# A change to a kernel

A Trainium2 kernel in Tile. Each change is traced through the code before it is run; then its result is given, and at the end why.

## The inputs

From the reference program:

~~~python
D_MODEL = 1024
BATCH = 1
SEQ = 512
DEPTH = 1
D_MIX = D_MODEL
MLSTM_WIDTH = D_MIX // 2
MLSTM_HEADS = 4
MLSTM_HEAD_DIM = MLSTM_WIDTH // MLSTM_HEADS
MLSTM_CHUNK = 64
CONV_WIDTH = 4
POOL_WIDTH = D_MIX - MLSTM_WIDTH
POOL_WINDOWS = (2, 4, 8, 16)
POOL_GROUPS = len(POOL_WINDOWS)
POOL_GROUP_DIM = POOL_WIDTH // POOL_GROUPS
N_IN = 4 * MLSTM_WIDTH + 2 * MLSTM_HEADS + POOL_WIDTH
N_EXPERTS = 32
TOP_K = 4
D_FF = D_MODEL
SWIGLU_LIMIT = 7.0
SWIGLU_ALPHA = 1.702
EXPERT_BLOCK = 128
EPS = 1e-5
CHUNK = 64
N_HEADS_SB = 8
HEAD_DIM_SB = 64
D_SB = N_HEADS_SB * HEAD_DIM_SB
N_GROUPS_SGU = 8
GROUP_DIM_SGU = 64
D_SGU = N_GROUPS_SGU * GROUP_DIM_SGU
SGU_CHUNK = 128
Q_BLOCK = 128
EPS_2 = 1e-6
IN_WIDTHS = (D_SB, D_SB, D_SB, D_SB, D_SGU, D_SGU, D_SGU, D_MODEL, D_MODEL)
D_IN = 4 * D_SB + 3 * D_SGU + 2 * D_MODEL
_drawn_inputs = setup_inputs
def setup_inputs(seed=0):
    out = dict(first_inputs(seed))
    for name, value in second_inputs(seed + 1).items():
        if name != "x":
            out[name + "_2"] = value
    return out
def setup_inputs(seed=0):
    import zlib
    import numpy as np
    out = dict(_drawn_inputs(seed))
    spreads = {}
    factors = {'ig_b': 200.0,
     'b_gate': 8.0,
     'b_up': 8.0,
     'b_down': 8.0,
     'sgu_ln_g_2': 3.307,
     'sgu_ln_b_2': 3.27,
     'b_spatial_2': 2.928}
    for name, (base, spread) in spreads.items():
        noise = np.random.default_rng([zlib.crc32(name.encode()), seed]).standard_normal(out[name].shape)
        drawn = base * np.exp(spread * noise) if base else spread * noise
        out[name] = __import__('jax').numpy.asarray(drawn.astype(out[name].dtype))
    for name, factor in factors.items():
        out[name] = (out[name] * factor).astype(out[name].dtype)
    return out
~~~

## The kernel

This version passes the check below. Parts that the changes do not touch are left out, as marked.

~~~python
import math
from contextlib import ExitStack
import concourse.bass as bass
import concourse.tile as tile
from concourse import mybir
F32 = mybir.dt.float32
F32R = mybir.dt.float32r
BF = mybir.dt.bfloat16
I32 = mybir.dt.int32
U32 = mybir.dt.uint32
AF = mybir.ActivationFunctionType
OP = mybir.AluOpType
X = mybir.AxisListType.X
S, D, P = 512, 1024, 128
NTC = S // P
KD = D // P
H1 = 4
H2, DH2 = 8, 64
NE, TOPK = 32, 4
C = 112
DW, FW = 9, 11
NR = 2
DE, DE2 = 5, 4
IN_ORDER = {mybir.EngineType.DVE, mybir.EngineType.Activation, mybir.EngineType.SP}
LAG = 2
N8, N4 = 17, 14
FILL = [[(0, 2), (0, 3)], [(1, 0)], [(1, 1), (1, 2)], [(1, 3)], [(0, 0), (0, 1)]]
ALL = slice(None)
def f32(ap):
    return ap.bitcast(F32)
def sl(pair, *idx):
    return pair[0][idx], pair[1][idx]
def row(ap, n):
    return bass.AP(tensor=ap.tensor, offset=ap.offset, ap=[[0, P], [1, n]])
class K:
    def __init__(self, tc, ctx, a):
        self.tc, self.nc, self.a = tc, tc.nc, a
        nc = self.nc
        self.c = c = ctx.enter_context(tc.tile_pool(name="consts", bufs=1))
        self.w = ctx.enter_context(tc.tile_pool(name="work", bufs=1))
        self.ps = ctx.enter_context(tc.tile_pool(name="psum", bufs=1, space=bass.MemoryType.PSUM))
        dr = ctx.enter_context(tc.tile_pool(name="dram", bufs=1, space=bass.MemoryType.DRAM))
        self.h2d = dr.tile([S, D], F32, name="h2d")
        self.x1d = dr.tile([S + C, D], F32, name="x1d")
        self.y1d = dr.tile([S, D], F32, name="y1d")
        self.half = None
        self.fixed, self.ready = None, []
        self.specs, self.loaded, self.used, self.depth = [], [], 0, 2
        self.stop = math.inf
        jp = c.tile([P, P], I32, name="jp")
        nc.gpsimd.iota(jp, pattern=[[1, P]], base=0, channel_multiplier=-1)
        self.jp = jp
        self.ident = c.tile([P, P], F32, name="ident")
        nc.vector.tensor_scalar(self.ident, jp, 0.0, None, op0=OP.is_equal)
        self.neghalf, self.one, self.zero, self.eps = (c.tile([P, 1], F32, name=n) for n in ("neghalf", "one", "zero", "eps"))
        for t, v in ((self.neghalf, -0.5), (self.one, 1.0), (self.zero, 0.0), (self.eps, 1e-5)):
            nc.vector.memset(t, v)
        self.posm = c.tile([P, NTC, NE], F32, name="posm")
        self.entry = c.tile([P, NTC, NE, 5], BF, name="entry")
        self.most = c.tile([P, 1], F32, name="most")
    def b8(self, name, shape=(P, 4, S), dt=F32):
        if self.fixed:
            return self.fixed[name]
        return self.w.tile(list(shape), dt, name=name, tag="b8", bufs=N8)
    def b4(self, name, shape=(P, D), dt=F32):
        if self.fixed:
            return self.fixed[name]
        return self.w.tile(list(shape), dt, name=name, tag="b4", bufs=N4)
    def tmp(self, name, shape=(P, S), dt=F32):
        return self.b4(name, shape, dt)
    def bank2(self, name, shape=(P, 2, S)):
        if self.fixed:
            return self.fixed[name]
        return self.ps.tile(list(shape), F32, name=name, tag="A", bufs=3)
    def bank(self, name, shape=(P, S)):
        if self.fixed:
            t = self.fixed["bank"]
            return t if len(shape) == 2 else t.rearrange("p (a b) -> p a b", b=shape[2])
        return self.ps.tile(list(shape), F32, name=name, tag="B", bufs=2)
    def mm_bank(self):
        if self.half is None:
            self.half = self.bank2("mm")
            return self.half[:, 0]
        t, self.half = self.half[:, 1], None
        return t
    def small(self, name, shape, dt=F32, bufs=1):
        return self.c.tile(list(shape), dt, name=name, tag=name, bufs=bufs)
    def fetch(self, n):
        while len(self.loaded) < min(self.used + n, len(self.specs), self.stop):
            src = self.specs[len(self.loaded)]
            t = self.b8("wr", (P, 2048))
            n_ = src.shape[1] * src.shape[2]
            self.onsync = self.nc.sync.dma_start(t[:, :n_].rearrange("p (a b) -> p a b", a=src.shape[1]), src)
            self.loaded.append((t, n_))
    def split(self, t, n, later=None):
        hi, lo = self.b8("wh", (P, 2048), F32R), self.b8("wl", (P, 2048), F32R)
        self.nc.scalar.copy(hi[:, :n], t[:, :n])
        def low():
            self.nc.vector.tensor_tensor(lo[:, :n], t[:, :n], f32(hi[:, :n]), op=OP.subtract)
        if later is None:
            low()
        else:
            later.append(low)
        return hi, lo
    def next_w(self, later=None):
        if self.ready:
            self.fetch(self.depth)
            return self.ready.pop(0)
        self.fetch(1)
        t, n = self.loaded[self.used]
        self.loaded[self.used] = None
        r = self.split(t, n, later)
        self.used += 1
        self.fetch(self.depth)
        return r
    def wblock(self, ntile=2, ncol=512):
        out = []
        for _ in range(ntile):
            hi, lo = self.next_w()
            out += [(hi[:, o:o + ncol], lo[:, o:o + ncol]) for o in range(0, 2048, ncol)]
        return out
    def hilo(self, src, hi, lo):
        self.nc.scalar.copy(hi, src)
        return self.nc.vector.tensor_tensor(lo, src, f32(hi), op=OP.subtract)
    def mm3(self, ps, l, r, start, stop):
        mm = self.nc.tensor.matmul
        mm(ps, l[0], r[0], start=start, stop=False)
        mm(ps, l[1], r[0], start=False, stop=False)
        mm(ps, l[0], r[1], start=False, stop=stop)
    def rstd(self, ss, scale, eps, n=1):
        m, r = self.small("ms%d" % n, [P, n], bufs=2), self.small("rs%d" % n, [P, n], bufs=2)
        self.nc.gpsimd.tensor_scalar(m, ss, scale, eps, op0=OP.mult, op1=OP.add)
        e = self.neghalf if n == 1 else self.neghalf.to_broadcast([P, n])
        self.nc.gpsimd.tensor_tensor(r, m, e, op=OP.pow)
        return r
    def norm(self, h, x, junk, eps, g):
        ss = self.small("ss", [P, 1], bufs=4)
        sq = self.nc.scalar.activation(junk, x, AF.Square, accum_out=ss)
        return sq, self.nc.vector.scalar_tensor_tensor(h, x, self.rstd(ss, 1.0 / D, eps), g, op0=OP.mult, op1=OP.mult)
    def transposes(self, src, use):
        n = src.shape[0]
        for k0 in range(0, src.shape[1] // P, 4):
            pt = self.bank("tp", (P, 4, P))[:, :, :n]
            for i in range(4):
                self.nc.tensor.transpose(pt[:, i], src[:, (k0 + i) * P:(k0 + i + 1) * P], self.ident[:n, :n])
            use(k0, pt)
    def new_hT(self):
        self.hT = [(self.b8("hTh", dt=F32R), self.b8("hTl", dt=F32R)) for _ in range(2)]
    def hT_chunk(self, h, c):
        s = slice(c * P, (c + 1) * P)
        def use(k0, pt):
            self.ondve = self.hilo(pt, *sl(self.hT[k0 // 4], ALL, ALL, s))
        self.transposes(h, use)
    def hT_at(self, kk, s=ALL):
        return sl(self.hT[kk // 4], ALL, kk % 4, s)
    def proj_T(self, w, m):
        p = self.mm_bank()
        for kk in range(KD):
            self.mm3(p, sl(w[kk], ALL, slice(m * P, (m + 1) * P)), self.hT_at(kk), kk == 0, kk == KD - 1)
        return p
    def proj_N(self, w, c, order=range(KD), p=None):
        p = self.mm_bank() if p is None else p
        for i, kk in enumerate(order):
            self.mm3(p, self.hT_at(kk, slice(c * P, (c + 1) * P)), w[i], i == 0, i == KD - 1)
        return p
def weight_order(a):
    def cols(w, c0, n=512):
        kt = min(2048 // n, w.shape[0] // P)
        return [w[r:r + kt * P, c0:c0 + n].rearrange("(a p) c -> p a c", p=P) for r in range(0, w.shape[0], kt * P)]
    def rows(w):
        return [w[r:r + 2 * P].rearrange("(a p) c -> p a c", p=P) for r in range(0, D, 2 * P)]
# ... lines 172 to 189 left out
def front(k):
# ... lines 191 to 193 left out
    xt = [k.b4("xt%d" % c) for c in range(NTC)]
    g1, junk, v = k.b4("g1"), k.b4("junk"), k.b8("v", (P, NTC, H1, P + 1))
    nc.gpsimd.memset(v[:, :, :, P:], 1.0)
    k.new_hT()
    later, wv, ps = [], [], {}
    def weights():
        hi, lo = k.next_w(later)
        wv.extend((hi[:, o:o + S], lo[:, o:o + S]) for o in range(0, 2048, S))
    def product(c, i):
        if i == 0:
            ps[c] = k.mm_bank()
        for n, (l, r) in enumerate(((0, 0), (1, 0), (0, 1))):
            for kk in range(4 * i, 4 * i + 4):
                nc.tensor.matmul(ps[c], k.hT_at(kk, slice(c * P, (c + 1) * P))[l], wv[kk][r],
                                 start=(n == 0 and kk == 0), stop=(n == 2 and kk == KD - 1))
        if i == 1:
            nc.scalar.copy(v[:, c, :, :P], ps[c].rearrange("p (h d) -> p h d", h=H1))
    def normed(c):
        k.norm(xt[c], xt[c], junk, 1e-5, g1)
    with tc.manual_schedule(engines=IN_ORDER | {mybir.EngineType.PE}):
        nc.sync.dma_start(xt[0], x[0])
        nc.sync.dma_start(g1, row(a["norm1_g"], D))
        k.fetch(1)
        nc.sync.dma_start(xt[1], x[1])
        k.fetch(2)
        for c in (2, 3):
            nc.sync.dma_start(xt[c], x[c])
        normed(0)
        weights()
# ... lines 223 to 246 left out
    ins = nc.scalar.activation(gsb[:8], pg[:8], AF.Identity, bias=gb8)
# ... lines 248 to 253 left out
    M, em = Mem[:, 0], Mem[:, 1]
    with tc.issue_after(ins.ins):
        pre = nc.scalar.preload_act_table_set("natural_log_exp_and_others")
    nc.scalar.activation(b, z, AF.Abs)
    with tc.issue_after(pre.ins):
        nc.scalar.activation(b, b, AF.Exp, scale=-1.0)
    nc.scalar.activation(b, b, AF.Ln, bias=1.0)
    nc.vector.scalar_tensor_tensor(z, z, 0.0, b, op0=OP.min, op1=OP.subtract)
    nc.vector.tensor_tensor_scan(b, k.one.to_broadcast([P, S]), z, 0.0, op0=OP.mult, op1=OP.add)
    nc.vector.tensor_tensor(G, G, b, op=OP.subtract)
    nc.vector.tensor_tensor_scan(M, G, k.zero.to_broadcast([P, S]), 0.0, op0=OP.max, op1=OP.max)
    nc.vector.tensor_tensor(em, b, M, op=OP.add)
    ins = nc.scalar.activation(em, em, AF.Exp, scale=-1.0)
# ... lines 267 to 269 left out
    def conv(p, blk):
        raw, acc = k.tmp("craw"), k.tmp("cacc")
        nc.scalar.copy(raw, p)
        nc.vector.tensor_scalar(acc, raw, cw[:, blk, 3:4], None, op0=OP.mult)
        for j in (2, 1, 0):
            d = 3 - j
            nc.vector.scalar_tensor_tensor(acc[:, d:], raw[:, :S - d], cw[:, blk, j:j + 1], acc[:, d:], op0=OP.mult, op1=OP.add)
        return acc
    def silu(acc, scale, out):
        sg = k.tmp("csg")
        with tc.issue_after(ins.ins):
            last = nc.scalar.activation(sg, acc, AF.Sigmoid)
        nc.vector.scalar_tensor_tensor(out, acc, scale, sg, op0=OP.mult, op1=OP.mult)
        return last
    kT, qT = k.b8("kT"), k.b8("qT")
    prev = None
    for i in range(8):
# ... lines 287 to 289 left out
        if prev:
            silu(*prev)
        prev = (acc, 128.0 ** -0.5, kT[:, i]) if i < 4 else (acc, 1.0, qT[:, i - 4])
    last = silu(*prev)
    later = k.small("later", [P, P])
# ... lines 295 to 301 left out
    nc.gpsimd.dma_start(hng, row(a["head_norm_g"], S))
    pooled, so = k.b8("pooled"), k.b8("so")
    def pool(g):
        if g == 0:
# ... lines 306 to 320 left out
    def out_gate(c):
        if c == 0:
            k.fw = k.wblock()
        p = k.proj_N(k.fw, c)
        if c < 2:
            nc.scalar.copy(so[:, c], p)
        else:
            with tc.issue_after(last.ins):
                nc.scalar.activation(so[:, c], p, AF.Sigmoid)
    nm = k.b8("nm")
    rs = k.small("rr", [P, H1, NTC])
    with tc.issue_after(last.ins):
        pre = nc.scalar.preload_act_table_set("natural_log_exp_and_others")
    def maxima(h):
        mm = k.b4("Mbd", (P, 2, S))
        Mb, Md = mm[:, 0], mm[:, 1].rearrange("p (c t) -> p c t", t=P)
        i1 = nc.gpsimd.partition_broadcast(Mb, M[32 * h:32 * h + 1, :])
        return Mb, Md, i1, nc.vector.tensor_tensor(Md, Mb.rearrange("p (c t) -> p c t", t=P), later[:, None, :].to_broadcast([P, 4, P]), op=OP.add)
    def weights(h, mm):
        Mb, Md = mm
        Es = []
        for j in range(NTC):
# ... lines 343 to 345 left out
            E = t[:, o:o + n]
            o += n
            Es.append(E)
            with tc.issue_after(pre.ins):
                ins = nc.scalar.activation(E[:, :P], Md[:, j], AF.Exp, bias=Gc[:, j, h:h + 1], scale=-1.0)
                if n > P:
                    ins = nc.scalar.activation(E[:, P:], Mb[:, j * P + P:], AF.Exp, bias=Gc[:, j, h:h + 1], scale=-1.0)
        return Es, ins
    *mm, onpool, ondve = maxima(0)
    for f, i in FILL[H1]:
        (pool, out_gate)[f](i)
    Es, last = weights(0, mm)
    for h in range(H1):
        if h + 1 < H1:
            *mm, onpool, ondve = maxima(h + 1)
        pn = k.bank2("pn")
        pn = pn[:, :, :2 * (P + 1)].rearrange("p a (b w) -> p a b w", b=2)
        for j in range(NTC):
            n0 = j * P
            pS, E = k.bank("pS")[:, :S - n0], Es[j]
            nc.tensor.matmul(pS, kT[:, h, n0:n0 + P], qT[:, h, n0:], start=True, stop=True)
            nc.vector.tensor_tensor(E, pS, E, op=OP.mult)
            for c in range(j, NTC):
                nc.tensor.matmul(pn[:, c // 2, c % 2], E[:, (c - j) * P:(c - j + 1) * P], v[:, j, h],
                                 start=(j == 0 and c % 2 == 0), stop=(j == c), skip_group_check=True)
        if h + 1 < H1:
            Es, last = weights(h + 1, mm)
        R, mu, ss = (k.small(n_, [P, NTC], bufs=2) for n_ in ("R", "hmu", "hss"))
        R4, den = R.rearrange("p (a b) -> p a b", a=2), pn[:, :, :, P]
        nc.scalar.activation(R4, den, AF.Abs)
# ... lines 376 to 393 left out
    for g in range(4):
        p = k.mm_bank()
        nc.tensor.matmul(p, pw[:, g], pooled[:, g], start=True, stop=True)
        yp = k.tmp("yp")
        nc.scalar.activation(yp, p, AF.Copy, scale=psc[:, g:g + 1])
        k.hilo(yp, *k.hT_at(4 + g))
    with tc.issue_after(last.ins):
        nc.scalar.activation(so[:, :2], so[:, :2], AF.Sigmoid)
    for c in range(NTC):
# ... lines 403 to 407 left out
    x1 = [k.b4("x1%d" % c) for c in range(NTC)]
    g2, g2c, br, wr = k.b4("g2"), k.small("g2c", [P, KD]), k.small("br", [P, NE]), k.small("wrt", [P, KD, NE])
    with tc.issue_after(onpool.ins), tc.issue_after(ondve.ins):
        for c in range(NTC):
            nc.gpsimd.dma_start(x1[c], x[c])
        nc.gpsimd.dma_start(g2, row(a["norm2_g"], D))
        nc.gpsimd.dma_start(g2c, a["norm2_c"])
        nc.gpsimd.dma_start(wr, a["w_router"].rearrange("(k p) e -> p k e", p=P))
        nc.gpsimd.dma_start(br, row(a["b_router"], NE))
        nc.vector.tensor_tensor(wr, wr, g2c[:, :, None].to_broadcast([P, KD, NE]), op=OP.mult)
        biases(k)
    r = Routes(k)
    k.xgs = [k.b4("xg%d" % i) for i in range(2)]
    with tc.issue_after(onpool.ins):
        for t in k.xgs:
            nc.gpsimd.memset(t, 0.0)
        zero = nc.gpsimd.dma_start(k.x1d[S:], k.xgs[0][:C])
    k.depth = DW
    lg0, ss = r.lg, k.small("ssr", [P, NTC, 3])
    for i in range(2):
# ... lines 428 to 430 left out
        for c in range(NTC):
            nc.vector.tensor_tensor(x1[c][:, cols], k.proj_N(w, c, order), x1[c][:, cols], op=OP.add)
            y = k.b4("h2")
            nc.scalar.activation(y[:, cols], x1[c][:, cols], AF.Square, scale=D ** -0.5, accum_out=ss[:, c, i:i + 1])
            for o in range(i + 1 if i else 0):
                half = slice(512 * o, 512 * (o + 1))
                nc.vector.tensor_tensor(y[:, half], x1[c][:, half], g2[:, half], op=OP.mult)
            ht = k.tmp("ht", (P, 4, P))
            k.transposes(x1[c][:, cols], lambda _, pt: nc.scalar.copy(ht, pt))
            pl = k.bank("plg")
            for kk in range(4):
                nc.tensor.matmul(pl[:, :NE], ht[:, kk], wr[:, 4 * i + kk], start=(kk == 0), stop=(kk == 3))
            if i == 0:
                nc.vector.tensor_copy(lg0[:, c], pl[:, :NE])
                with tc.issue_after(zero.ins):
                    nc.gpsimd.tensor_scalar(ss[:, c, :1], ss[:, c, :1], 1e-5, None, op0=OP.add)
                continue
# ... lines 448 to 452 left out
            nc.vector.scalar_tensor_tensor(lg0[:, c], lg0[:, c], rs, br, op0=OP.mult, op1=OP.add)
            k.onact = nc.scalar.activation(y, y, AF.Copy, scale=rs)
            sent = nc.scalar.dma_start(k.h2d[c * P:(c + 1) * P, :], y)
            if c == NTC - 1:
                with tc.issue_after(sent.ins):
                    nc.scalar.dma_start(k.x1d[c * P:(c + 1) * P, :], x1[c])
            r.chunk(c, pl, rs)
    k.routes = r
def biases(k):
    nc, a = k.nc, k.a
# ... lines 463 to 477 left out
class Routes:
# ... lines 479 to 482 left out
        k.slots = k.small("slots", [P, C])
# ... lines 484 to 497 left out
    def chunk(self, c, p, r):
# ... lines 499 to 507 left out
        for cc in range(c + 1):
            nc.tensor.matmul(pp[:, :NE], self.tri if cc == c else self.ones, self.mb[:, cc], start=(cc == 0), stop=(cc == c))
        nc.vector.scalar_tensor_tensor(k.posm[:, c], pp[:, :NE], 1.0, self.mb[:, c], op0=OP.add, op1=OP.mult)
        for e in range(2):
# ... lines 512 to 514 left out
    def gates(self):
        k, nc = self.k, self.k.nc
        T = NTC
        gs, gd, rem = k.small("gs", [P, T]), k.small("gd", [P, T, NE]), k.small("rem", [P, T, NE])
        nc.vector.tensor_tensor(gd, self.lg, self.v8[:, :, 0:1].to_broadcast([P, T, NE]), op=OP.subtract)
        nc.scalar.activation(gd, gd, AF.Exp)
        nc.vector.tensor_tensor(gd, gd, self.mb, op=OP.mult)
        nc.vector.tensor_reduce(gs, gd, axis=X, op=OP.add)
        nc.vector.reciprocal(gs, gs)
        nc.vector.tensor_tensor(gd, gd, gs[:, :, None].to_broadcast([P, T, NE]), op=OP.mult)
        parts = [k.entry[:, :, :, i] for i in (2, 3, 4)]
        nc.vector.tensor_copy(parts[0], gd)
        nc.vector.tensor_tensor(rem, gd, parts[0], op=OP.subtract)
        nc.vector.tensor_copy(parts[1], rem)
        nc.vector.tensor_tensor(rem, rem, parts[1], op=OP.subtract)
        nc.vector.tensor_copy(parts[2], rem)
        pt = k.bank("ptot")
        for c in range(T):
            nc.tensor.matmul(pt[:, :NE], self.ones, self.mb[:, c], start=(c == 0), stop=(c == T - 1))
        nc.vector.tensor_reduce(k.most, pt[:, :NE], axis=X, op=OP.max)
def words(k, out, places):
    k.nc.vector.tensor_scalar(out, places, -1.0, k.row1, op0=OP.mult, op1=OP.add)
def rows_of(k, tok, ti, tf):
    placed = k.nc.vector.tensor_scalar(ti, tok, k.spare[:C], None, op0=OP.add)
    k.nc.vector.tensor_scalar(tf, tok, k.spare[:C], None, op0=OP.add)
    return placed
def at_slots(k, places):
    shp = [P, NTC, C]
    return k.slots[:, None, :].to_broadcast(shp), places[:, :, None].to_broadcast(shp)
def lists(k, places, entries, name):
    nc, n = k.nc, places.shape[2]
    pt = k.bank("pl")
    for e in range(n):
        if n == 1:
            oh = k.routes.first[:, :, 0]
        else:
            if e % 4 == 0:
                oh4 = k.b4("oh4", (P, 4, NTC, C), BF)
            oh = oh4[:, e % 4]
        nc.vector.tensor_tensor(oh, *at_slots(k, places[:, :, e]), op=OP.is_equal)
        for c in range(NTC):
            nc.tensor.matmul(pt[:C, 8 * e:8 * e + 5], oh[:, c], entries[:, c, e], start=(c == 0), stop=(c == NTC - 1))
    L = pt[:C, :8 * n].rearrange("p (e w) -> p e w", w=8)
    tok = k.small("tok" + name, [P, n], bufs=2)[:C]
    nc.vector.tensor_reduce(tok, L[:, :, :2], axis=X, op=OP.add)
    ti, tf, ga = (k.small(t + name, [P, n], dt, bufs=2)[:C] for t, dt in (("ti", I32), ("tf", F32), ("ga", F32)))
    rows_of(k, tok, ti, tf)
    nc.vector.tensor_reduce(ga, L[:, :, 2:5], axis=X, op=OP.add)
    return [(ti[:, e:e + 1], ga[:, e:e + 1], tf[:, e:e + 1]) for e in range(n)]
def first_rows(k):
    nc, pt = k.nc, k.bank("pl")
    for e in range(2):
        for c in range(NTC):
            for i in range(2):
                nc.tensor.matmul(pt[:C, e:e + 1], k.routes.first[:, c, e], k.entry[:, c, e, i:i + 1],
                                 start=(c + i == 0), stop=(c + i == NTC))
    ti, tf = k.small("ti2", [P, 2], I32)[:C], k.small("tf2", [P, 2])[:C]
    return ti, tf, rows_of(k, pt[:C, :2], ti, tf)
def first_gates(k):
    nc, pt = k.nc, k.bank("pl")
    for e in range(2):
        for c in range(NTC):
            nc.tensor.matmul(pt[:C, 4 * e:4 * e + 3], k.routes.first[:, c, e], k.entry[:, c, e, 2:], start=(c == 0), stop=(c == NTC - 1))
    ga = k.small("ga2", [P, 2])[:C]
    nc.vector.tensor_reduce(ga, pt[:C, :8].rearrange("p (e w) -> p e w", w=4)[:, :, :3], axis=X, op=OP.add)
    return ga
def moe(k):
    nc, tc, a = k.nc, k.tc, k.a
    xgs = k.xgs
    def gather(xg, rows):
        nc.gpsimd.indirect_dma_start(out=xg[:C], out_offset=None, in_=k.h2d,
                                     in_offset=bass.IndirectOffsetOnAxis(ap=rows, axis=0),
                                     bounds_check=S - 1, oob_is_err=False)
    def add_rows(y, rows):
        nc.gpsimd.indirect_dma_start(out=k.x1d, out_offset=bass.IndirectOffsetOnAxis(ap=rows, axis=0),
                                     in_=y[:C], in_offset=None, bounds_check=S + C - 1, oob_is_err=False, compute_op=OP.add)
    info = {}
    def listed(e0, n):
        es = slice(e0, e0 + n)
        info.update(zip(range(e0, e0 + n), lists(k, k.posm[:, :, es], k.entry[:, :, es], str(n))))
    ti, tf, placed = first_rows(k)
    for e in range(2):
        gather(xgs[e], ti[:, e:e + 1])
    k.fetch(FW)
    k.depth = 9
    bias, sel, self_ = k.bias, k.sel, k.self_
    def parts_T(src, name):
        hl = k.b4(name + "h", (P, KD, C), F32R), k.b4(name + "l", (P, KD, C), F32R)
        def use(k0, pt):
            k.ondve = k.hilo(pt, *sl(hl, ALL, slice(k0, k0 + 4)))
        k.transposes(src[:C], use)
        return hl
    def product(xT, b, one_of, get, steps=()):
        steps = iter(steps)
        p = k.bank2("pe")
        for i in range(2):
            nc.tensor.matmul(p[:C, i], one_of.to_broadcast([64, C]), b[:, i * 512:(i + 1) * 512], start=True, stop=False)
        hi, o = None, 0
        for kk in range(KD):
            if hi is None or o == hi.shape[1]:
                (hi, lo), o = get(), 0
            xh, xl = xT[0][:, kk], xT[1][:, kk]
            for n_, (l, r) in enumerate(((xh, hi), (xh, lo), (xl, hi))):
                for j in range(2):
                    nc.tensor.matmul(p[:C, j], l, r[:, o + j * 512:o + (j + 1) * 512], start=False, stop=(kk == KD - 1 and n_ == 2))
            o += D
            if o == hi.shape[1]:
                next(steps, None)
        return p[:C].rearrange("p a b -> p (a b)")
    lim = 7.0 / (1.0 + math.exp(-1.702 * 7.0))
    def gate(xT, one_of, get):
        p = product(xT, bias[0], one_of, get)
        sg = k.b4("sg")[:C]
        nc.scalar.activation(sg, p, AF.Sigmoid, scale=1.702)
        nc.vector.tensor_tensor(sg, p, sg, op=OP.mult)
        return sg
    def up(sg, xT, one_of, get):
        p = product(xT, bias[1], one_of, get)
        u = k.b4("u")[:C]
        nc.vector.tensor_scalar(u, p, 8.0, -6.0, op0=OP.min, op1=OP.max)
        nc.vector.scalar_tensor_tensor(u, sg, lim, u, op0=OP.min, op1=OP.mult)
        return u
    def down(aT, one_of, get, steps=()):
        return product(aT, bias[2], one_of, get, steps)
    def result(p, rows, g):
        y = k.b4("y")[:C]
        nc.scalar.activation(y, p, AF.Copy, scale=g)
        add_rows(y, rows)
    def longer_lists():
        trips = k.small("trips", [P, 1], I32)
        nc.vector.tensor_scalar(trips, k.most, float(C), float(NE), op0=OP.is_gt, op1=OP.mult)
        n = nc.values_load(trips[0:1, 0:1], min_val=0, max_val=NE)
        k4 = (P, KD, C)
        t = {"wr": k.b4("lwr"), "wh": k.b4("lwh", dt=F32R), "wl": k.b4("lwl", dt=F32R),
             "xh": k.b4("lxh", k4, F32R), "xl": k.b4("lxl", k4, F32R), "sg": k.b4("lsg"), "u": k.b4("lu")}
        for n_, i in t.items():
            nc.gpsimd.memset(i if n_ == "u" else f32(i[:, 0, :1]) if n_[0] == "x" else f32(i[:, :1]), 0.0)
        t["pe"], t["bank"] = k.bank2("lpe"), k.bank("lb")
        nc.vector.memset(t["pe"][:, 0, :1], 0.0)
        nc.vector.memset(t["bank"][:, :1], 0.0)
        t["ah"], t["al"], t["y"] = t["xh"], t["xl"], t["sg"]
        k.fixed = t
        with tc.For_i(0, n) as ev:
            one = bass.ds(ev, 1)
            pe, ae = k.small("pe", [P, NTC, 1]), k.small("ae", [P, NTC, 1, 5], BF)
            sf, sr = k.small("sf", [64, 1]), k.small("sr", [64, 1], F32R)
            nc.vector.tensor_copy(pe, k.posm[:, :, one])
            nc.vector.tensor_copy(ae, k.entry[:, :, one, :])
            nc.vector.tensor_copy(sf, self_[:, one])
            nc.vector.tensor_copy(sr, sf)
            ws = [a[w][one].rearrange("e r c -> (e r) c") for w in ("w_gate", "w_up", "w_down")]
            for r in range(1, -(-S // C)):
                pr = k.small("pr", [P, NTC, 1], bufs=2)
                nc.vector.tensor_scalar(pr, pe, -float(r * C), None, op0=OP.add)
                words(k, ae[:, :, :, 0], pr)
                (ti, ga, _), = lists(k, pr, ae, "x")
                gather(t["u"], ti)
                def stream():
                    for w in ws:
                        for r0 in range(0, D, P):
                            wr = k.b8("wr")
                            nc.sync.dma_start(wr, w[r0:r0 + P])
                            yield k.split(wr, D)
                it = stream()
                get = lambda: next(it)
                xT = parts_T(t["u"], "x")
                u = up(gate(xT, sr, get), xT, sr, get)
                result(down(parts_T(u, "a"), sr, get), ti, ga)
        k.fixed = None
    def weighted(p, g):
        y, yl = k.b4("yh", dt=F32R)[:C], k.b4("yl", dt=F32R)[:C]
        nc.scalar.activation(y, p, AF.Copy, scale=g)
        nc.vector.scalar_tensor_tensor(yl, p, g, f32(y), op0=OP.mult, op1=OP.subtract)
        return y, yl
    def next_aT(out):
        yield
        out.append(parts_T(u, "a"))
        yield
    with tc.issue_after(k.onact.ins), tc.issue_after(placed.ins):
        k.ready = [k.next_w() for _ in range(NR)]
        k.routes.gates()
        ga = first_gates(k)
    for i in range(2):
        info[i] = ti[:, i:i + 1], ga[:, i:i + 1], tf[:, i:i + 1]
    longer_lists()
    xT = parts_T(xgs[0], "x")
    for e in range(NE + 1):
        if e % 8 == 4 and e + 4 < NE:
            listed(e + 4, 8)
        if e < NE:
            one = sel[:, e:e + 1]
            sg = gate(xT, one, k.next_w)
        if e == 1:
            listed(2, 6)
            gather(xgs[0], info[2][0])
        if e == NE - 2:
            k.stop = k.used + 24
            places(k, [info[NE - 2][2], info[NE - 1][2]])
        if 0 < e < NE:
            aT = parts_T(u, "a")
        if e < NE:
            u = up(sg, xT, one, k.next_w)
        if e + 1 < NE:
            xT = parts_T(xgs[(e + 1) % 2], "x")
        if 0 < e < NE - 2:
            gather(xgs[e % 2], info[e + 2][0])
        if e:
            d = e - 1
            rows, g, tf = info[d]
            if d < NE - 2:
                result(down(aT, sel[:, d:d + 1], k.next_w), rows, g)
            elif d == NE - 2:
                k.depth = DE
                aT1 = []
                p = down(aT, sel[:, d:d + 1], k.next_w, next_aT(aT1))
            else:
                with tc.manual_schedule(engines=IN_ORDER):
                    before_last(k)
                    k.depth = DE2
                    k.ready = [k.next_w() for _ in range(4)]
                    ys = [weighted(p, info[d - 1][1])]
                    p = down(aT1[0], sel[:, d:d + 1], k.next_w)
                    k.wv = [k.next_w()]
                    ys.append(weighted(p, g))
                    later = []
                    k.wv.append(k.next_w(later))
                    next_norms(k, ys, later.pop())
def before_last(k):
    nc = k.nc
    k.xs = [k.b8("xs%d" % i, (P, 2, D)) for i in range(2)]
    k.gf, k.g2 = k.b4("gf"), k.b4("gg")
    def load(c):
        nc.sync.dma_start(k.xs[c // 2][:, c % 2], k.x1d[c * P:(c + 1) * P, :])
    k.stop += 2
    k.fetch(6)
    load(0)
    nc.sync.dma_start(k.gf, row(k.a["normf_g"], D))
    load(1)
    nc.sync.dma_start(k.g2, row(k.a["norm_g_2"], D))
    load(2)
    load(3)
    k.stop = math.inf
def places(k, tfs):
    nc = k.nc
    io, iof, k.ohs = k.tmp("io5", dt=I32), k.tmp("iof5"), k.b4("ohT", (P, 2, S), F32R)
    nc.gpsimd.iota(io, pattern=[[1, S]], base=0, channel_multiplier=0)
    nc.vector.tensor_copy(iof, io)
    for n, tf in enumerate(tfs):
        nc.vector.tensor_scalar(k.ohs[:C, n], iof[:C], tf, None, op0=OP.is_equal)
def next_norms(k, ys, low):
    nc = k.nc
    k.new_hT()
    hs, y1s, rs = {}, {}, {}
    def squares(c):
        p, x = k.bank2("pc"), k.xs[c // 2][:, c % 2]
        h, y1 = hs[c], y1s[c] = k.b4("h"), k.b4("y1")
        for i in range(2):
            parts = [(0, ys[0][0]), (0, ys[0][1]), (1, ys[1][0]), (1, ys[1][1])]
            for m, (n, y) in enumerate(parts):
                nc.tensor.matmul(p[:, i], k.ohs[:C, n, c * P:(c + 1) * P], y[:, 512 * i:512 * (i + 1)], start=(m == 0), stop=(m == 3))
        nc.vector.tensor_tensor(x, p.rearrange("p a b -> p (a b)"), x, op=OP.add)
        st = k.small("st", [P, 2], bufs=2)
        nc.scalar.activation(h, x, AF.Square, accum_out=st[:, :1])
        nc.vector.tensor_tensor(y1, x, k.gf, op=OP.mult)
        nc.scalar.activation(h, y1, AF.Square, accum_out=st[:, 1:])
        m, r = k.small("st_m", [P, 2], bufs=2), k.small("st_r", [P, 2], bufs=2)
        nc.gpsimd.tensor_scalar(m[:, :1], st[:, :1], 1.0 / D, 1e-5, op0=OP.mult, op1=OP.add)
        nc.gpsimd.tensor_scalar(st[:, :1], m[:, :1], 1e-6, None, op0=OP.mult)
        nc.gpsimd.tensor_scalar(m[:, 1:], st[:, 1:], 1.0 / D, None, op0=OP.mult)
        nc.gpsimd.tensor_tensor(m[:, 1:], m[:, 1:], st[:, :1], op=OP.add)
        k.onpool = nc.gpsimd.tensor_tensor(r, m, k.neghalf.to_broadcast([P, 2]), op=OP.pow)
        rs[c] = r
    def normed(c):
        nc.vector.scalar_tensor_tensor(hs[c], y1s[c], rs[c][:, 1:], k.g2, op0=OP.mult, op1=OP.mult)
    def transposed(c):
        k.hT_chunk(hs[c], c)
        k.onact = nc.scalar.activation(y1s[c], y1s[c], AF.Copy, scale=rs[c][:, :1])
        nc.scalar.dma_start(k.y1d[c * P:(c + 1) * P, :], y1s[c])
    squares(0)
    low()
    normed(0)
    squares(1)
    transposed(0)
    for c in range(1, NTC):
        normed(c)
        if c + 1 < NTC:
            squares(c + 1)
        transposed(c)
def back(k):
    nc, tc, a = k.nc, k.tc, k.a
    v = k.b8("v")
    wv = [(hi[:, o:o + 512], lo[:, o:o + 512]) for hi, lo in k.wv for o in range(0, 2048, 512)]
    for c in range(NTC):
        nc.scalar.copy(v[:, c], k.proj_N(wv, c))
    k.depth = 4
    with tc.issue_after(k.ondve.ins), tc.issue_after(k.onact.ins):
        w = k.wblock()
    qT, kT = k.b8("qT"), k.b8("kT")
    for m in range(4):
        nc.scalar.activation(qT[:, m], k.proj_T(w, m), AF.Copy, scale=DH2 ** -0.5)
# ... lines 815 to 822 left out
    bs = k.small("bs", [P, 8])
    with tc.issue_after(k.onpool.ins), tc.issue_after(kc.ins):
        nc.gpsimd.dma_start(wsT, a["w_spatial"])
        nc.gpsimd.memset(wsT[64:, :, :64], 0.0)
# ... lines 827 to 829 left out
    k.depth = 2
    av = k.b8("av")
    vn, u = k.b8("vn", (P, 8, NTC, 64)), k.b8("u")
    def spatial(h):
        if h % 4 == 0:
            k.sw = k.wblock()
        c = h % 4
        p = k.proj_N(k.sw, c, p=k.bank("ps"))
        if h < 4:
            nc.scalar.copy(vn[:, :, c, :], p.rearrange("p (g d) -> p g d", g=8))
        else:
            nc.scalar.copy(u[:, c], p)
    with tc.issue_after(kc.ins):
        pre = nc.scalar.preload_act_table_set("natural_log_exp_and_others")
    units = []
# ... lines 845 to 852 left out
    def weights(unit):
        n = D if len(unit) == 3 else S
        z, e = k.bank2("z")[:, :, :n // 2], k.b4("e", (P, n))
        e2 = e.rearrange("p (a b) -> p a b", a=2)
        for h, c, o in unit:
            rows, blk, w = slice(DH2 * (h % 2), DH2 * (h % 2 + 1)), h // 2, (c + 1) * P
            zc, o = z[:, 2 * o // n], o % (n // 2)
            nc.tensor.matmul(zc[:, o:o + w], qT[rows, blk, c * P:w], kT[rows, blk, :w], start=(o == 0), stop=True, skip_group_check=True)
            nc.tensor.matmul(zc[:, o + c * P:o + w], idb, neg, start=False, stop=True, skip_group_check=True)
        nc.vector.tensor_scalar(e2, z, 40.0, None, op0=OP.min)
        nc.scalar.activation(e, e, AF.Exp)
# ... lines 864 to 868 left out
    def values(unit, z, e, pas):
        n = e.shape[1]
        for o in range(0, n, P):
            i = o % (n // 2)
            nc.tensor.transpose(z[:, 2 * o // n, i:i + P], e[:, o:o + P], k.ident)
        t = k.b4("wT", (P, n))
        nc.scalar.copy(t.rearrange("p (a b) -> p a b", a=2), z)
        for h, c, o in unit:
            pa = pas.get(h // 2)
            if pa is None:
                pa = pas[h // 2] = k.bank("pa", (P, NTC, P))
            for j in range(c + 1):
                nc.tensor.matmul(pa[:, c, DH2 * (h % 2):DH2 * (h % 2 + 1)], t[:, o + j * P:o + (j + 1) * P], v[:, j, h * DH2:(h + 1) * DH2],
                                 start=(h % 2 == 0 and c == 3 and j == 0), stop=(j == c), skip_group_check=True)
    todo, pas, k.half = [], {}, None
    with tc.issue_after(pre.ins):
        for i in range(len(units) + LAG):
            if i < len(units):
# ... lines 887 to 898 left out
    def gated_T(p, y, yT, c):
        s = k.tmp("sz")
        nc.scalar.activation(s, p, AF.Sigmoid)
        nc.vector.tensor_tensor(s, p, s, op=OP.mult)
        nc.vector.tensor_tensor(s, s, y, op=OP.mult)
        k.transposes(s, lambda _, pt: k.hilo(pt, *sl(yT, ALL, ALL, slice(c * P, (c + 1) * P))))
    def gelus(ins):
        with tc.issue_after(ins.ins):
            for c in range(NTC):
                nc.scalar.activation(vn[:, :, c, :], vn[:, :, c, :], AF.Gelu_apprx_tanh)
            ins = nc.scalar.activation(u, u, AF.Gelu_apprx_tanh)
        for c in range(NTC):
            group_norm(c)
        return ins
# ... lines 913 to 925 left out
    def branch(y, g, use, between=lambda ins: ins):
        ins = last
        for i in range(2):
            w = k.wblock()
            for m in range(4):
                p = k.proj_T(w, m)
                with tc.issue_after(ins.ins):
                    sg = nc.scalar.activation(g[i][:, m], p, AF.Sigmoid)
            if i == 0:
                ins = between(sg)
        for i in range(2):
            w = k.wblock(1)
            for m in range(4):
# ... lines 939 to 941 left out
                use(i, m, p)
    yaT = (k.b8("yaTh", dt=F32R), k.b8("yaTl", dt=F32R))
    w = k.wblock()
    with tc.issue_after(last.ins):
        for c in range(NTC):
            gated_T(k.proj_N(w, c), av[:, c], yaT, c)
    k.depth = 1
    ga = [k.b8("ga%d" % i) for i in range(2)]
    branch(yaT, ga, lambda i, m, p: nc.vector.tensor_tensor(ga[i][:, m], p, ga[i][:, m], op=OP.mult), gelus)
    for g in range(8):
        p = k.bank("pmix")
        nc.tensor.matmul(p[:, :256], wsT[:, g], vn[:, g].rearrange("p n d -> p (n d)"), start=True, stop=True)
        ug = u[:, :, g * 64:(g + 1) * 64]
        nc.vector.scalar_tensor_tensor(ug, p[:, :256].rearrange("p (n d) -> p n d", n=NTC), bs[:, g:g + 1], ug, op0=OP.add, op1=OP.mult)
    ybT = (k.b8("ybTh", dt=F32R), k.b8("ybTl", dt=F32R))
    w = k.wblock()
    for c in range(NTC):
        gated_T(k.proj_N(w, c), u[:, c], ybT, c)
    gb = [k.b8("gb%d" % i) for i in range(2)]
    def merge(i, m, p):
        if not (i or m):
            k.new_hT()
        nc.vector.tensor_tensor(gb[i][:, m], p, gb[i][:, m], op=OP.mult)
        nc.vector.tensor_tensor(gb[i][:, m], ga[i][:, m], gb[i][:, m], op=OP.add)
        k.hilo(gb[i][:, m], *k.hT_at(4 * i + m))
    branch(ybT, gb, merge)
    x3 = [k.b4("x3%d" % c) for c in range(NTC)]
    yr = [k.b4("yr%d" % c) for c in range(NTC)]
    fg, junk, ms = k.b4("fg"), k.b4("junk"), k.small("Gc", [P, NTC, 4])
    with tc.issue_after(k.onsync.ins):
        for c in range(NTC):
            nc.sync.dma_start(yr[c], k.y1d[c * P:(c + 1) * P, :])
        nc.sync.dma_start(fg, row(a["final_norm_g"], D))
    def out(c):
        for i in range(2):
            cols = slice(512 * i, 512 * (i + 1))
            nc.vector.scalar_tensor_tensor(x3[c][:, cols], x3[c][:, cols], ms[:, c, 2:3], fg[:, cols], op0=OP.mult, op1=OP.mult)
            nc.sync.dma_start(a["out"][c * P:(c + 1) * P, cols], x3[c][:, cols])
    for i in range(2):
        w = k.wblock()
        cols = slice(512 * i, 512 * (i + 1))
        with tc.manual_schedule(engines={mybir.EngineType.DVE}):
            for c in range(NTC):
                nc.vector.tensor_tensor(x3[c][:, cols], k.proj_N(w, c), yr[c][:, cols], op=OP.add)
                nc.scalar.activation(junk[:, cols], x3[c][:, cols], AF.Square, scale=D ** -0.5, accum_out=ms[:, c, i:i + 1])
                if i == 0:
                    nc.gpsimd.tensor_scalar(ms[:, c, :1], ms[:, c, :1], 1e-6, None, op0=OP.add)
                else:
                    nc.gpsimd.tensor_tensor(ms[:, c, 1:2], ms[:, c, :1], ms[:, c, 1:2], op=OP.add)
                    nc.gpsimd.tensor_tensor(ms[:, c, 2:3], ms[:, c, 1:2], k.neghalf, op=OP.pow)
# ... lines 992 to 994 left out
def whole(tc, a):
    with ExitStack() as ctx:
        k = K(tc, ctx, a)
        front(k)
        moe(k)
        back(k)
_OUT = (1, S, D)
def _laid_out(i):
    import numpy as np
    def cols(v):
        return v.reshape(-1, P).T
    one = {n: i[n][0] for n in ("x", "norm1_g", "w_in", "w_out", "pool_w", "norm2_g", "w_router", "b_router", "w_gate",
                                "b_gate", "w_up", "b_up", "w_down", "b_down")}
    one |= {n: i[n + "_2"][0] for n in ("w_up_a", "w_up_b")}
    one |= {n: i[n][0] for n in ("norm_g_2", "w_in_2", "w_out_2")}
    one["normf_g"], one["final_norm_g"] = i["normf_g"], i["final_norm_g_2"]
    one["conv_w"] = i["conv_w"][0].reshape(4, 8, P).transpose(2, 1, 0)
    one["norm2_c"] = cols(i["norm2_g"][0])
    one["head_norm_g"], one["pool_scale"] = i["head_norm_g"][0], cols(i["pool_scale"][0])
    one["gate_b"] = np.concatenate([i["ig_b"][0], i["fg_b"][0]]).reshape(8, 1)
    one["w_spatial"] = i["w_spatial_2"][0].transpose(2, 0, 1)
    one["b_spatial"] = i["b_spatial_2"][0].T
    one["sgu_ln_g"], one["sgu_ln_b"] = i["sgu_ln_g_2"][0].reshape(-1), i["sgu_ln_b_2"][0].reshape(-1)
    return {n: np.ascontiguousarray(v) for n, v in one.items()}
def kernel(**inputs):
    import numpy as np
# ... lines 1021 to 1024 left out
    aps = {n: nc.dram_tensor("in_" + n, v.shape, mybir.dt.from_np(v.dtype), kind="ExternalInput").ap()
           for n, v in arrays.items()}
    out = nc.dram_tensor("out_0", _OUT, F32, kind="ExternalOutput").ap()
# ... lines 1028 to 1033 left out
~~~

## The check

Each version is built for the chip and then run in the instruction-level simulator with its race detector on. The run must end, and the outputs must be finite and agree with the reference within bounds. A version can fail by a data race, a semaphore race, a deadlock, NaN or inf, wrong values, a read of memory that it has not written, or a refusal by the build. The simulator fills memory that was never written with NaN and refuses most reads of bytes that still belong to an earlier tile. Tile gives a tile its slot at its first write; tiles of one tag take their slots in the order in which the code first writes them, while other ready work may be reordered; a deadlock over slots is found when the kernel is built.

## Change 1, to the kernel above

~~~diff
--- before.py
+++ after.py
@@ -22,6 +22,7 @@
 NR = 2
 DE, DE2 = 5, 4
 IN_ORDER = {mybir.EngineType.DVE, mybir.EngineType.Activation, mybir.EngineType.SP}
+LOOP_AT = 8
 LAG = 2
 N8, N4 = 17, 14
 FILL = [[(0, 2), (0, 3)], [(1, 0)], [(1, 1), (1, 2)], [(1, 3)], [(0, 0), (0, 1)]]
@@ -609,17 +610,16 @@
         p = k.bank2("pe")
         for i in range(2):
             nc.tensor.matmul(p[:C, i], one_of.to_broadcast([64, C]), b[:, i * 512:(i + 1) * 512], start=True, stop=False)
-        hi, o = None, 0
-        for kk in range(KD):
-            if hi is None or o == hi.shape[1]:
-                (hi, lo), o = get(), 0
-            xh, xl = xT[0][:, kk], xT[1][:, kk]
-            for n_, (l, r) in enumerate(((xh, hi), (xh, lo), (xl, hi))):
-                for j in range(2):
-                    nc.tensor.matmul(p[:C, j], l, r[:, o + j * 512:o + (j + 1) * 512], start=False, stop=(kk == KD - 1 and n_ == 2))
-            o += D
-            if o == hi.shape[1]:
-                next(steps, None)
+        for k0 in range(0, KD, 2):
+            hi, lo = get()
+            for i in range(2):
+                kk = k0 + i
+                xh, xl = xT[0][:, kk], xT[1][:, kk]
+                for n_, (l, r) in enumerate(((xh, hi), (xh, lo), (xl, hi))):
+                    for j in range(2):
+                        o = i * D + j * 512
+                        nc.tensor.matmul(p[:C, j], l, r[:, o:o + 512], start=False, stop=(kk == KD - 1 and n_ == 2))
+            next(steps, None)
         return p[:C].rearrange("p a b -> p (a b)")
     lim = 7.0 / (1.0 + math.exp(-1.702 * 7.0))
     def gate(xT, one_of, get):
@@ -645,7 +645,7 @@
         nc.vector.tensor_scalar(trips, k.most, float(C), float(NE), op0=OP.is_gt, op1=OP.mult)
         n = nc.values_load(trips[0:1, 0:1], min_val=0, max_val=NE)
         k4 = (P, KD, C)
-        t = {"wr": k.b4("lwr"), "wh": k.b4("lwh", dt=F32R), "wl": k.b4("lwl", dt=F32R),
+        t = {"wr": k.b8("lwr", (P, 2048)), "wh": k.b8("lwh", (P, 2048), F32R), "wl": k.b8("lwl", (P, 2048), F32R),
              "xh": k.b4("lxh", k4, F32R), "xl": k.b4("lxl", k4, F32R), "sg": k.b4("lsg"), "u": k.b4("lu")}
         for n_, i in t.items():
             nc.gpsimd.memset(i if n_ == "u" else f32(i[:, 0, :1]) if n_[0] == "x" else f32(i[:, :1]), 0.0)
@@ -671,10 +671,10 @@
                 gather(t["u"], ti)
                 def stream():
                     for w in ws:
-                        for r0 in range(0, D, P):
-                            wr = k.b8("wr")
-                            nc.sync.dma_start(wr, w[r0:r0 + P])
-                            yield k.split(wr, D)
+                        for r0 in range(0, D, 2 * P):
+                            wr = k.b8("wr", (P, 2048))
+                            nc.sync.dma_start(wr.rearrange("p (a b) -> p a b", a=2), w[r0:r0 + 2 * P].rearrange("(a p) c -> p a c", p=P))
+                            yield k.split(wr, 2048)
                 it = stream()
                 get = lambda: next(it)
                 xT = parts_T(t["u"], "x")
@@ -690,20 +690,23 @@
         yield
         out.append(parts_T(u, "a"))
         yield
-    with tc.issue_after(k.onact.ins), tc.issue_after(placed.ins):
-        k.ready = [k.next_w() for _ in range(NR)]
-        k.routes.gates()
-        ga = first_gates(k)
-    for i in range(2):
-        info[i] = ti[:, i:i + 1], ga[:, i:i + 1], tf[:, i:i + 1]
-    longer_lists()
-    xT = parts_T(xgs[0], "x")
     for e in range(NE + 1):
         if e % 8 == 4 and e + 4 < NE:
             listed(e + 4, 8)
         if e < NE:
             one = sel[:, e:e + 1]
-            sg = gate(xT, one, k.next_w)
+            if e == 0:
+                with tc.issue_after(k.onact.ins), tc.issue_after(placed.ins):
+                    k.ready = [k.next_w() for _ in range(NR)]
+                xT = parts_T(xgs[0], "x")
+                with tc.issue_after(k.ondve.ins):
+                    sg = gate(xT, one, k.next_w)
+                k.routes.gates()
+                ga = first_gates(k)
+                for i in range(2):
+                    info[i] = ti[:, i:i + 1], ga[:, i:i + 1], tf[:, i:i + 1]
+            else:
+                sg = gate(xT, one, k.next_w)
         if e == 1:
             listed(2, 6)
             gather(xgs[0], info[2][0])
@@ -739,6 +742,8 @@
                     later = []
                     k.wv.append(k.next_w(later))
                     next_norms(k, ys, later.pop())
+        if e == LOOP_AT:
+            longer_lists()
 def before_last(k):
     nc = k.nc
     k.xs = [k.b8("xs%d" % i, (P, 2, D)) for i in range(2)]
~~~

### Trace

1. The diff, hunk by hunk.
 - A constant `LOOP_AT = 8` is added.
 - `product` walks weight tiles as four pairs of k-blocks instead of testing `hi.shape[1]`. It touches `p` (tag A), `xT`, and `hi`/`lo` columns.
 - `longer_lists` takes `lwr`, `lwh`, `lwl` from tag b8 as (P, 2048) instead of from b4.
 - `stream` loads 256 rows per DMA and splits 2048 columns.
 - The setup before the expert loop (ready weights, gates, first gates, first `xT`) moves into trip e = 0, with the gate product ahead of `gates()`.
 - `longer_lists()` now runs at the end of trip e = 8.

2. `product`, indices. KD = 8, so k0 = 0, 2, 4, 6 with one `get()` each, as `next_w` gives one 2048-column tile per two k-blocks. For i = 0, o is 0 and 512; for i = 1, 1024 and 1536. The old code reached the same offsets with `o += D`. At k0 = 6, i = 1, kk = 7 and n_ = 2, `stop` is true for j = 0 and 1. The bias matmuls still carry the only `start=True`, one per bank. By the Trainium skill's PSUM page, the first matmul clears bits over its own 2 KiB bank, and p[:, 0] and p[:, 1] are separate 2 KiB halves. Accumulation is unchanged.

3. `steps`. Formerly `next(steps, None)` ran when o reached 2048, which is after each tile for `next_w`. It still runs four times. `next_aT` calls `parts_T(u, "a")` on its second resume, so `aT1` holds one entry before `aT1[0]` is read. The loop passes no steps.

4. `stream`, shape and row order. `w[r0:r0 + 2 * P].rearrange("(a p) c -> p a c", p=P)` puts row r0 + a*128 + p at partition p, column a*1024 + c. The destination view is `wr.rearrange("p (a b) -> p a b", a=2)`, b = 1024. `product` reads block i at column i*1024 with kk = k0 + i, so row block kk meets `xT[..][:, kk]`. r0 = 0, 256, 512, 768 per weight, 12 yields over three weights; gate, up and down take 4 each, 12 in all. The generator does not run dry. Partitions come from dim 0 on the SBUF side, as the Trainium skill's SBUF page requires.

5. Are all 2048 columns written before they are read? The memset touches only `f32(i[:, :1])`. Inside the body the DMA writes all of `wr`, `scalar.copy(hi[:, :n], ...)` with n = 2048 writes all of `wh`, and the subtraction all of `wl`. Closed by `yield k.split(wr, 2048)`. In fixed mode `b8` returns `self.fixed[name]`, keys wr, wh, wl, all (P, 2048). One physical set is reused for each yield, and Tile orders these reuses as accesses to the same tile.

6. b8 slots (17) at e = 8. `k.depth` is 9, so after the last `next_w` of down for d = 7 nine `wr` tiles are fetched and unused. The pairs of that product end with its matmuls, and `k.ready` was emptied in e = 0. Across the loop: 9 + 3 = 12. While the last product runs, eight slots remain for pairs; its four pairs are released by matmuls that need nothing from `longer_lists`. So the memsets of `lwr`, `lwh`, `lwl` get slots without a cycle. Each b8 slot already holds 8 KiB, so the pool does not grow.

7. b4 slots (14) across the loop. Live at the end of e = 8: `xgs` (2), `xT` for e = 9 (2), and `u` of e = 8, read by `parts_T(u, "a")` at e = 9 (1). The loop adds `lxh`, `lxl`, `lsg`, `lu` (4). Total 9. Before the change it was 7 + 2 = 9, so the demand from printed lines is equal. Whether `biases` holds b4 tiles is left out, but it would add the same to both. `sg` and `y` of finished trips drain through the multiply and `add_rows`.

8. Does the loop overwrite the outer `u` or `xT`? Inside `longer_lists`, `u = up(...)`, `xT`, `it` and `get` are assigned, hence local. The buffers are the fixed tiles. The outer `u` occupies another b4 slot, live because a later instruction reads it. No alias.

9. PSUM. Tag A has 3 double banks, B has 2. At the end of e = 8 the down product is read by `result`, then released; `lpe` and `lb` take one each. Both get their slot from `vector.memset`. The next product at e = 9 comes after the loop. Each bank that is accumulated starts with `start=True`, so the memset value does not matter.

10. Data the late loop reads. `k.most` is written in `gates()` at e = 0, before `trips` at e = 8. `k.posm` and `k.entry` columns 2..4 are complete by then, and the printed lines of trips 0..8 do not rewrite them. The loop overwrites `k.routes.first[:, :, 0]` through the n == 1 branch of `lists`; the earlier readers are `first_rows` and `first_gates`, both traced at or before e = 0. No printed line reads `first` later. `lists` with n = 6 and n = 8 use `oh4`.

11. Tables live across the loop. `listed(8, 8)` at e = 4 writes `ti8`, `ga8`, `tf8`; the loop uses names ending in "x". So `info[9..15]` survive. The next `listed(16, 8)` is at e = 12, in the second buffer.

12. DRAM. `add_rows` accumulates into `k.x1d`, and the Trainium skill's DMA page warns that an accumulate beside another access to the same bytes loses data unless the earlier DMA is awaited. Both the loop and the trips name the tile `k.x1d`, so Tile carries the dependency. The final `load(c)` in `before_last` comes after all of them. Addition is reordered only in rounding.

13. The e = 0 block. Could `issue_after(k.ondve.ins)` make a cycle? `k.ondve` is the last subtraction of `parts_T(xgs[0], "x")`. The DVE instructions of `gate` placed behind it are the low parts of tiles 3 and 4 and the multiply into `sg`. `parts_T` needs the gather, which needs `ti` from `rows_of`; none needs those low parts. b8 peak: 9 fetched, 2 ready pairs and 2 new pairs give 17, equal to N8, and pair 1 is freed by matmuls waiting only on `xT` and bias. A new `wr` reuses a slot of a split tile. No cycle.

14. `info[0]` and `info[1]` are filled in e = 0; first read is `info[0]` at e = 1 (d = 0). `ga` comes from `first_gates`, after `gates()` wrote the gate columns. `listed(2, 6)` at e = 1 also follows `gates()`. The gate product itself reads no gate column.

15. Weighing. No fault was found in indices, slots, PSUM or ordering. The riskiest new access is the set of b8 loop buffers claimed amid nine prefetched tiles, closed by 9 + 3 = 12 of `N8` = 17; next is `u` kept over the loop, closed by its own live b4 slot. What remains is unseen behaviour of the builder around a loop in mid-stream. The forecast is a pass.

Verdict before the run: it passes the check (chance of passing: 86 in 100).

### Result

The version passed the check.

## Why change 1 passed

A near version deadlocked:

~~~text
DeadlockException: Deadlock detected!
Tile tp_5517 (needed by I-5518, InstMatmult from kernel.py::146) is waiting for a slot of tag 'B' of pool 'psum' (bufs=2); all of that tag's slots are held by lb_4315, tp_5510.
Tile lu_4306 (needed by I-4313, InstMemset from kernel.py::652) is waiting for a slot of tag 'b4' of pool 'work' (bufs=14); all of that tag's slots are held by bias_1290, bias_1296, bias_1303, lsg_4305, lwh_4301, lwl_4302, lwr_4300, lxh_4303, lxl_4304, u_4182, xg0_1337, xg1_1338, xh_4185, xl_4186.
[cut]
~~~

From that version to this one (the hunks that bear on the fault; 3 others are left out):

~~~diff
--- before.py
+++ after.py
@@ -647,5 +646,5 @@
         n = nc.values_load(trips[0:1, 0:1], min_val=0, max_val=NE)
         k4 = (P, KD, C)
-        t = {"wr": k.b4("lwr"), "wh": k.b4("lwh", dt=F32R), "wl": k.b4("lwl", dt=F32R),
+        t = {"wr": k.b8("lwr", (P, 2048)), "wh": k.b8("lwh", (P, 2048), F32R), "wl": k.b8("lwl", (P, 2048), F32R),
              "xh": k.b4("lxh", k4, F32R), "xl": k.b4("lxl", k4, F32R), "sg": k.b4("lsg"), "u": k.b4("lu")}
         for n_, i in t.items():
~~~

The likeliest place to break is tag b4 (`bufs=N8` is b8; b4 has `N4` = 14 slots) when `longer_lists()` runs after trip e = 8. That placement keeps five expert tiles alive across the loop: two `xgs`, the `xT` pair for trip 9, and `u`, which `aT = parts_T(u, "a")` reads next.

The near version made `lwr`, `lwh`, `lwl` with `k.b4`. Its message lists all 14 holders: three `bias`, `xg0`, `xg1`, `u_4182`, `xh_4185`, `xl_4186`, and the loop's `lwr`, `lwh`, `lwl`, `lxh`, `lxl`, `lsg`. `lu_4306` is a fifteenth. In this deadlock none of the five expert tiles is released while `lu` waits, and the loop cannot start without `lu`. The wait of `tp_5517` on tag B, where `lb_4315` is held, is likely a consequence of the stalled loop.

Here `"wr": k.b8("lwr", (P, 2048))` and its two siblings leave b4 with 3 + 2 + 3 + 4 = 12 of 14. On b8 they meet nine prefetched tiles: 12 of 17. The rewritten `stream` follows from the 2048-column width; `product` no longer has to test `hi.shape[1]`. The other hunks between the two versions are not printed, and the printed part of the message names no b8 tile.

The rule, that a later first write has to wait when all of that tag's slots are held, comes from the message.

The trace in hindsight. The forecast was right. Step 7 decided it: printed b4 demand is 9 both before (7 loop tiles + 2 `xgs`) and after (4 + 2 + 2 + 1). It rested on left-out `biases`, whose three tiles the near message shows, so the total is 12 of 14; the step never set its total against 14. Step 15 ranked the b8 buffers as riskiest, while the near failure was in b4. Step 6's count of 12 on b8 recounts correctly. Step 11's "`info[9..15]` survive" is incomplete: d = 8 at trip 9 also reads `info[8]`, held in the same tables. Step 10 rested partly on unprinted lines about `first`. The pass settles the slot doubts; the loop on a chip is not run.

To carry over. When a block that claims long-held tiles moves into the middle of a loop, count per tag the tiles live across its new place, including ones made far away, against that tag's `bufs`.
